# A change to a kernel

A Trainium2 kernel in raw Bass for eight cores. Each change is traced through the code before it is run; then its result is given, and at the end why.

## The inputs

From the reference program:

~~~python
D_MODEL = 2048
BATCH = 1
SEQ = 256
DEPTH = 1
CHUNK = 64
Q_BLOCK = 128
EPS = 1e-6
MLA_HEADS = 8
MLA_NOPE = 128
MLA_ROPE = 64
MLA_V = 128
MLA_Q_LORA = 512
MLA_KV_LORA = 512
ROPE_THETA = 10000.0
MLA_WIDTH = MLA_HEADS * MLA_V
POOL_WINDOWS = (2, 4, 8, 16)
POOL_GROUPS = 4
POOL_GROUP_W = 256
POOL_WIDTH = POOL_GROUPS * POOL_GROUP_W
GLA_HEADS = 4
GLA_DK = 128
GLA_DV = 256
GLA_GATE_RANK = 16
GLA_GATE_TAU = 16.0
GLA_QK_WIDTH = GLA_HEADS * GLA_DK
GLA_WIDTH = GLA_HEADS * GLA_DV
N_BRANCH = 3
BRANCH_WIDTH = 1024
SPLIT_SIZES = (MLA_Q_LORA, MLA_KV_LORA, MLA_ROPE, MLA_WIDTH,
               POOL_WIDTH, POOL_WIDTH,
               GLA_QK_WIDTH, GLA_QK_WIDTH, GLA_WIDTH,
               GLA_GATE_RANK, GLA_WIDTH,
               N_BRANCH * D_MODEL)
N_IN = sum(SPLIT_SIZES)
kernel_name = "hybrid_mla_pool_gla_gated_merge"
_drawn_inputs = setup_inputs
def setup_inputs(seed: int = 0) -> dict:
    key = jax.random.key(seed)
    ks = jax.random.split(key, 16)
    f32 = jnp.float32
    def nrm(k, shape, fan_in):
        return jax.random.normal(k, shape, f32) * (fan_in ** -0.5)
    def gain(k, shape):
        return 1.0 + 0.02 * jax.random.normal(k, shape, f32)
    return {
        "x": jax.random.normal(ks[0], (BATCH, SEQ, D_MODEL), f32),
        "positions": jnp.broadcast_to(jnp.arange(SEQ, dtype=jnp.int32)[None, :], (BATCH, SEQ)),
        "norm_g": gain(ks[1], (DEPTH, D_MODEL)),
        "w_in": nrm(ks[2], (DEPTH, D_MODEL, N_IN), D_MODEL),
        "b_merge": 0.02 * jax.random.normal(ks[3], (DEPTH, N_BRANCH, D_MODEL), f32),
        "mla_q_norm": gain(ks[4], (DEPTH, MLA_Q_LORA)),
        "mla_kv_norm": gain(ks[5], (DEPTH, MLA_KV_LORA)),
        "mla_w_uq": nrm(ks[6], (DEPTH, MLA_Q_LORA, MLA_HEADS * (MLA_NOPE + MLA_ROPE)), MLA_Q_LORA),
        "mla_w_ukv": nrm(ks[7], (DEPTH, MLA_KV_LORA, MLA_HEADS * (MLA_NOPE + MLA_V)), MLA_KV_LORA),
        "pool_w": nrm(ks[8], (DEPTH, POOL_GROUPS, POOL_GROUP_W, POOL_GROUP_W), POOL_GROUP_W),
        "pool_scale": gain(ks[9], (DEPTH, POOL_WIDTH)),
        "gla_w_gate": nrm(ks[10], (DEPTH, GLA_GATE_RANK, GLA_QK_WIDTH), GLA_GATE_RANK),
        "gla_b_gate": 0.02 * jax.random.normal(ks[11], (DEPTH, GLA_QK_WIDTH), f32),
        "gla_norm": gain(ks[12], (DEPTH, GLA_WIDTH)),
        "w_branch": nrm(ks[13], (DEPTH, N_BRANCH, BRANCH_WIDTH, D_MODEL), BRANCH_WIDTH),
        "w_out": nrm(ks[14], (DEPTH, D_MODEL, D_MODEL), D_MODEL),
        "final_norm": gain(ks[15], (D_MODEL,)),
    }
def setup_inputs(seed=0):
    import zlib
    import numpy as np
    out = dict(_drawn_inputs(seed))
    spreads = {}
    factors = {'norm_g': 3.685,
     'b_merge': 8.0,
     'mla_q_norm': 50.145,
     'mla_kv_norm': 48.646,
     'pool_scale': 95.559,
     'gla_b_gate': 41.222,
     'gla_norm': 200.0,
     'final_norm': 20.689}
    for name, (base, spread) in spreads.items():
        noise = np.random.default_rng([zlib.crc32(name.encode()), seed]).standard_normal(out[name].shape)
        drawn = base * np.exp(spread * noise) if base else spread * noise
        out[name] = __import__('jax').numpy.asarray(drawn.astype(out[name].dtype))
    for name, factor in factors.items():
        out[name] = (out[name] * factor).astype(out[name].dtype)
    return out
~~~

## The kernel

This version passes the check below. Parts that the changes do not touch are left out, as marked.

~~~python
from contextlib import ExitStack
import numpy as np
import concourse.bass as bass
from concourse import mybir
from concourse.alu_op_type import AluOpType as ALU
ACT = mybir.ActivationFunctionType
F32 = mybir.dt.float32
I32 = mybir.dt.int32
AX_X = mybir.AxisListType.X
CORES = 8
P = 128
D = 2048
SEQ = 256
TB = SEQ // P
OWN = SEQ // CORES
G4 = P // OWN
CHUNK = 64
EPS = 1e-6
HEADS, NOPE, ROPE, DV = 8, 128, 64, 128
HALF = ROPE // 2
QW = NOPE + ROPE
LORA = 512
G_HEADS, G_DK, G_DV, G_RANK, G_TAU = 4, 128, 256, 16, 16.0
WINDOWS = (2, 4, 8, 16)
GROUPS = 4
WIDTH = 1024
NEG = -1e30
KT = D // P
LT = LORA // P
NCOL = 512
SMALL = ROPE + G_RANK
C_Q, C_KV, C_KROPE, C_ZA = 0, LORA, 2 * LORA, 2 * LORA + ROPE
C_UB = C_ZA + WIDTH
C_ZB = C_UB + WIDTH
C_QC = C_ZB + WIDTH
C_VC = C_QC + 2 * LORA
C_LR = C_VC + WIDTH
C_ZC = C_LR + G_RANK
C_GATES = C_ZC + WIDTH
RING = 22528
LANDINGS = 16
PAIRED = ("branch0", "branch1", "branch2", "out")
W_COLS = C_VC - C_ZA
G_COLS = WIDTH + 3 * D
W_UB, W_ZB, W_Q, W_K = C_UB - C_ZA, C_ZB - C_ZA, C_QC - C_ZA, C_QC + LORA - C_ZA
G_GATES = WIDTH
SLOTS = {"lat": (4, 4, 2 * LORA), "w": (KT, 1, W_COLS), "g": (KT, 1, G_COLS), "vc": (8, 2, WIDTH), "uq": (4, 1, HEADS * QW),
         "uk": (1, HEADS, LORA), "uv": (2, 2, WIDTH), "pool": (1, 2 * GROUPS, 256), "out": (7, 2, D), "last": (2, 1, D)}
for _n in range(3):
    SLOTS[f"branch{_n}"] = (4, 2, D)
def _all(name):
    return [(name, k) for k in range(SLOTS[name][0])]
def _some(name, first, end):
    return [(name, k) for k in range(first, end)]
STREAM = (_all("lat") + _some("w", 0, 3) + _all("uq") + _some("w", 3, 5) + _all("uk") + _some("w", 5, KT) + _some("g", 0, 2) + _all("pool")
          + _some("g", 2, 3) + _all("uv") + _some("g", 3, KT) + [s for name in ("vc", "branch1", "branch0", "branch2", "out", "last") for s in _all(name)])
AT = {slot: n for n, slot in enumerate(STREAM)}
def ring_places():
    sizes = [SLOTS[name][1] * SLOTS[name][2] for name, _ in STREAM]
    places, room_after, head = [], [], 0
    for s, size in enumerate(sizes):
        if head + size > RING:
            head = 0
        older = [n for n in range(s) if places[n] < head + size and head < places[n] + sizes[n]]
        room_after.append(max(older[-1] + 1 if older else 0, s - LANDINGS + 1, 0))
        places.append(head)
        head += size
    return places, room_after
PLACE, ROOM_AFTER = ring_places()
K_ID, K_FREQ, K_CAUSAL = 0, P, P + HALF
K_BAND = K_CAUSAL + TB * OWN
K_END = K_BAND + P
R_BIAS, R_FNORM, R_POOL, R_GLA = 0, 3 * NCOL, 4 * NCOL, 4 * NCOL + 256
R_END = R_GLA + 256
M_RNE = 12582912.0
TWO_PI = 2 * np.pi
def _top(x, bits):
    m, e = np.frexp(x)
    return float(np.ldexp(np.round(np.ldexp(m, bits)), int(e) - bits))
# ... lines 80 to 82 left out
TURNS = []
# ... lines 84 to 87 left out
def token_order(core):
    return (np.arange(SEQ) + (core + 1) * OWN) % SEQ
def shape_constants(core):
    c = np.zeros((P, K_END), np.float32)
# ... lines 92 to 94 left out
    tok = token_order(core)
    own = tok[-OWN:]
    causal = (tok[:, None] <= own[None, :]).astype(np.float32)
    c[:, K_CAUSAL:K_CAUSAL + TB * OWN] = causal.reshape(TB, P, OWN).transpose(1, 0, 2).reshape(P, TB * OWN)
    near = tok[P:]
    for g, w in enumerate(WINDOWS):
        count = np.minimum(own + 1, w).astype(np.float32)
        inside = (near[:, None] <= own[None, :]) & (near[:, None] > own[None, :] - w)
        c[:, K_BAND + g * OWN:K_BAND + (g + 1) * OWN] = inside / count[None, :] - (near[:, None] == own[None, :])
    return c
def chunk_mask(core):
    tok = token_order(core)
    return np.where(tok // CHUNK <= tok[-1] // CHUNK, 0.0, NEG).astype(np.float32)[None]
def trunk_kernel(nc, x, positions, consts, mask, rows, spread, gains, gate_w, small_w, w_in, mla_w_uq, mla_w_ukT, mla_w_uv,
                 pool_w, w_branch, w_out, out):
    w_in_d = w_in.rearrange("(t p) n -> p t n", p=P)
    source = {
        "lat": w_in_d[:, :, 0:2 * LORA], "w": w_in_d[:, :, C_ZA:C_VC], "g": w_in_d[:, :, C_ZC:C_ZC + G_COLS], "vc": w_in_d[:, :, C_VC:C_VC + WIDTH],
        "uq": mla_w_uq.rearrange("(t p) n -> p t n", p=P),
        "uk": mla_w_ukT, "uv": mla_w_uv.rearrange("(t p) n -> p t n", p=P),
        "pool": pool_w.rearrange("g (t p) n -> p (g t) n", p=P), "out": w_out.rearrange("(k p t) n -> p k (t n)", p=P, t=2),
        "last": w_out[D - 2 * P:D, :].rearrange("(p t) n -> p t n", t=2),
    }
    for n in range(3):
        source[f"branch{n}"] = w_branch[n].rearrange("(k p t) n -> p k (t n)", p=P, t=2)
    with ExitStack() as ctx:
        def sb(name, shape, dt=F32):
            return ctx.enter_context(nc.sbuf_tensor(name, shape, dt))[tuple(slice(None) for _ in shape)]
        def sem(name):
            return ctx.enter_context(nc.semaphore(name))
# ... lines 125 to 132 left out
        glaT = h_all[:, 0:KT * P].rearrange("p (k t) -> p k t", k=KT)
# ... lines 134 to 136 left out
        q_lat, q_latT, mix_latT, soft = (head_mem[:, n * WIDTH:(n + 1) * WIDTH] for n in range(4))
# ... lines 138 to 140 left out
        mix_latT = mix_latT.rearrange("p (k q) -> p k q", k=LT)
# ... lines 142 to 152 left out
        N_ANG = 3 * HALF
# ... lines 154 to 170 left out
        za, zb, zc = sb("za", [P, 256]), sb("zb", [P, 256]), sb("zc", [P, 256])
        pooled, pooledT = sb("pooled", [P, 256]), sb("pooledT", [P, 2, P])
        lr_tok = pooled[:, 0:TB * G_RANK].rearrange("p (b r) -> p b r", b=TB)
        ya, yb, yc = sb("ya", [P, 256]), sb("yb", [P, 256]), sb("yc", [P, 256])
        yaT, ybT, ycT = sb("yaT", [P, 2, P]), sb("ybT", [P, 2, P]), sb("ycT", [P, 2, P])
# ... lines 176 to 191 left out
        peak, neg_peak, row_sum, row_inv = stat[:, 12:14], stat[:, 14:16], stat[:, 16:18], stat[:, 18:20]
# ... lines 193 to 196 left out
        bank = [ctx.enter_context(nc.psum_tensor(f"bank{k}", [P, NCOL], F32))[:, :] for k in range(8)]
        slot_landed = [sem(f"slot_landed{k}") for k in range(LANDINGS)]
        x_landed = [sem(f"x_landed{k}") for k in range(TB)]
        slot_used, const_landed, rows_landed = (sem("slot_used"), sem("const_landed"), sem("rows_landed"))
# ... lines 201 to 206 left out
        pool_mixed, poolT_done, za_done, zb_silu = (sem("pool_mixed"), sem("poolT_done"), sem("za_done"), sem("zb_silu"))
        zb_done, zc_silu, zc_done, angle_step = (sem("zb_done"), sem("zc_silu"), sem("zc_done"), sem("angle_step"))
# ... lines 209 to 219 left out
        lat_mixed, mix_latT_done, scores_ready = (sem("lat_mixed"), sem("mix_latT_done"), sem("scores_ready"))
        scores_done, peak_done, probs_done, inv_done = (sem("scores_done"), sem("peak_done"), sem("probs_done"), sem("inv_done"))
        probs_turned, probsT_done, ya_done = (sem("probs_turned"), sem("probsT_done"), sem("ya_done"))
        ya_turned, yaT_done, pooled_done = (sem("ya_turned"), sem("yaT_done"), sem("pooled_done"))
        pooled_turned, pooledT_done, yb_done = (sem("pooled_turned"), sem("pooledT_done"), sem("yb_done"))
        yb_turned, ybT_done, qc_done, k_dec_done = (sem("yb_turned"), sem("ybT_done"), sem("qc_done"), sem("k_dec_done"))
        qc_turned, q_dec_done, coef_ready, coef_done = (sem("qc_turned"), sem("q_dec_done"), sem("coef_ready"), sem("coef_done"))
        gla_mixed, glaT_done, o_ssq, o_ms, o_rstd = (sem("gla_mixed"), sem("glaT_done"), sem("o_ssq"), sem("o_ms"), sem("o_rstd"))
# ... lines 228 to 232 left out
        lr_turned = sem("lr_turned")
        def group(j):
            return slice(j * OWN, (j + 1) * OWN)
        MERGE_ORDER = (1, 0, 2)
        KR_BANKS = (3, 6)
        K_BANKS, QC_BANK = (3, 6), 7
        ZC_BANK, GATE_BANKS = 4, (5, 6, 7)
        LINEAR_BANK = 3
        VC_BANK, YC_BANK, OUT_BANK = 0, 4, 5
        BRANCH_BANK = (1, 2, 3)
        block = ctx.enter_context(nc.Block())
        @block.sync
        def _(sp):
# ... lines 246 to 248 left out
            for s, (name, k) in enumerate(STREAM):
                n, kts, cols = SLOTS[name]
                if ROOM_AFTER[s]:
                    sp.wait_ge(slot_used, ROOM_AFTER[s])
                dst, src = ring[:, PLACE[s]:PLACE[s] + kts * cols], source[name]
                if name in PAIRED:
# ... lines 255 to 261 left out
        def _(pe):
            mm = nc.tensor.matmul
            def slot(name, k):
                n, kts, cols = SLOTS[name]
                s = AT[name, k]
                pe.wait_ge(slot_landed[s % LANDINGS], 16 * (s // LANDINGS + 1))
                return ring[:, PLACE[s]:PLACE[s] + kts * cols].rearrange("p (t n) -> p t n", t=kts)
            def project_slot(name, k, dst, width, stationary, opened=False):
                n, kts, cols = SLOTS[name]
                w = slot(name, k)
                for t in range(kts):
                    kt = k * kts + t
                    for j in range(G4):
                        last = mm(dst[group(j), 0:width], stationary(kt, j), w[:, t, j * width:(j + 1) * width],
                                  start=kt == 0 and not opened, stop=kt == n * kts - 1)
                last.then_inc(slot_used, 1)
            def project(name, dst, width, stationary, opened=False):
                for k in range(SLOTS[name][0]):
                    project_slot(name, k, dst, width, stationary, opened)
            def own(kt, j):
                return h_own[:, kt, :]
# ... lines 283 to 299 left out
            def spread_rows(n):
                if n:
                    pe.wait_ge(rows_copied, n)
                mm(bank[7], spread_in, row_in[:, n * NCOL:(n + 1) * NCOL], start=True, stop=True).then_inc(rows_spread, 1)
# ... lines 304 to 307 left out
            for kt in range(KT):
# ... lines 309 to 318 left out
                if kt % 4 == 3:
                    last.then_inc(slot_used, 1)
                if kt < R_END // NCOL:
                    spread_rows(kt)
            def gates_and_pool(kt, w):
                first, end = kt == 0, kt == KT - 1
                w_z = w[:, 0:W_Q].rearrange("p (s n) -> p s n", s=3)
                for j in range(G4):
                    mm(bank[4][group(j), :].rearrange("p (s n) -> p s n", s=2), h_own[:, kt, :], w_z[:, 0:3:2, j * 256:(j + 1) * 256],
                       start=first, stop=end)
                for j in range(G4):
                    mm(bank[5][group(j), 0:256], poolT[:, kt, group(j)], w_z[:, 1, j * 256:(j + 1) * 256], start=first, stop=end)
            def linear_qk(kt, w):
                first, end = kt == 0, kt == KT - 1
                for h in range(G_HEADS):
                    mm(bank[QC_BANK][group(h), 0:G_DK], h_own[:, kt, :], w[:, W_Q + h * G_DK:W_Q + (h + 1) * G_DK], start=first, stop=end)
                for h in range(G_HEADS):
                    last = mm(bank[K_BANKS[h // 2]][:, h % 2 * SEQ:(h % 2 + 1) * SEQ], w[:, W_K + h * G_DK:W_K + (h + 1) * G_DK], hT[:, kt, :],
                              start=False, stop=end and h % 2 == 1)
                last.then_inc(slot_used, 1)
            def wide(first_kt, end_kt):
                for kt in range(first_kt, end_kt):
                    w = slot("w", kt)[:, 0]
                    gates_and_pool(kt, w)
                    linear_qk(kt, w)
            def turn(dst, src, ready, at, done):
                pe.wait_ge(ready, at)
                for n in range(2):
                    last = nc.tensor.transpose(dst[:, n * P:(n + 1) * P], src.rearrange("p (c t) -> p t c", t=2)[:, n], ident)
                last.then_inc(done, 1)
            def gates_and_zc(first_kt, end_kt):
                for kt in range(first_kt, end_kt):
                    first, end = kt == 0, kt == KT - 1
                    w = slot("g", kt)[:, 0]
                    for j in range(G4):
                        mm(bank[ZC_BANK][group(j), 0:256], h_own[:, kt, :], w[:, j * 256:(j + 1) * 256], start=first, stop=end)
                    for n in range(3):
                        for j in range(G4):
                            at = G_GATES + n * D + j * NCOL
                            last = mm(bank[GATE_BANKS[n]][group(j), :], h_own[:, kt, :], w[:, at:at + NCOL], start=first, stop=end)
                    last.then_inc(slot_used, 1)
            w = slot("w", 0)[:, 0]
            gates_and_pool(0, w)
# ... lines 362 to 393 left out
            pe.wait_ge(krT_done, 1)
            project("uq", bank[0], 2 * QW, lambda kt, j: cqT[:, kt, :])
            wide(3, 4)
            pe.wait_ge(lrT_done, 1)
# ... lines 398 to 404 left out
            pe.wait_ge(qT_done, 2)
            w = slot("uk", 0)
            for m in range(2):
                for j in range(G4):
                    last = mm(bank[m][group(j), :], qnT[:, m, group(j)], w[:, 2 * j + m, :], start=True, stop=True)
            last.then_inc(slot_used, 1)
            wide(5, 6)
            for m in range(2):
                pe.wait_ge((q_lat_low, q_lat_high)[m], 1)
                for kt in range(LT):
                    last = nc.tensor.transpose(bank[(2, 0)[m]][:, kt * P:(kt + 1) * P], q_lat[:, m, kt * P:(kt + 1) * P], ident)
                last.then_inc(q_lat_turned, 1)
            wide(6, KT)
            pe.wait_ge(q_latT_low, 1)
            pe.wait_ge(q_latT_high, 1)
            pe.wait_ge(mask_landed, 16)
            pe.wait_ge(ones_set, 1)
            for m in range(2):
                part = slice(m * SEQ, (m + 1) * SEQ)
                for kt in range(LT):
                    for j in range(G4):
                        mm(bank[1][group(j), part], q_latT[:, m, kt, group(j)], ckvT[:, kt, :], start=kt == 0, stop=False)
                for j in range(G4):
                    mm(bank[1][group(j), part], qrT[:, m, group(j)], krT, start=False, stop=False)
                for j in range(G4):
                    last = mm(bank[1][group(j), part], ones[0:1, 0:OWN], mask_row, start=False, stop=True)
            last.then_inc(scores_ready, 1)
            pe.wait_ge(za_done, 1)
            pe.wait_ge(zb_silu, 1)
            pe.wait_ge(pooled_done, 1)
            pe.wait_ge(k_copied, 2)
            pe.wait_ge(qc_done, 1)
            gates_and_zc(0, 1)
            for n in range(2):
                last = nc.tensor.transpose(bank[LINEAR_BANK][:, n * P:(n + 1) * P], pooled[:, n * P:(n + 1) * P], ident)
            last.then_inc(pooled_turned, 1)
            pe.wait_ge(probs_done, 2)
            for tb in range(TB):
                for m in range(2):
                    n = TB * tb + m
                    last = nc.tensor.transpose(bank[2][:, n * P:(n + 1) * P], probs[:, m, tb * P:(tb + 1) * P], ident)
            last.then_inc(probs_turned, 1)
            gates_and_zc(1, 2)
            pe.wait_ge(pooledT_done, 1)
            w = slot("pool", 0)
            for kt in range(2):
                for g in range(GROUPS):
                    last = mm(bank[LINEAR_BANK][group(g), 0:256], pooledT[:, kt, group(g)], w[:, 2 * g + kt, :], start=kt == 0, stop=kt == 1)
            last.then_inc(slot_used, 1)
            pe.wait_ge(probsT_done, 1)
            for n in range(2):
                for m in range(2):
                    kt = 2 * n + m
                    for tb in range(TB):
                        last = mm(bank[n][:, m * 2 * P:(m + 1) * 2 * P], c_tok[:, tb, kt * P:(kt + 1) * P],
                                  probsT[:, tb].rearrange("p m q -> p (m q)"), start=tb == 0, stop=tb == TB - 1)
                last.then_inc(lat_mixed, 1)
            gates_and_zc(2, 3)
            turn(bank[LINEAR_BANK], yb, yb_done, 1, yb_turned)
            pe.wait_ge(mix_latT_done, 2)
            w = [slot("uv", k) for k in range(2)]
            for m in range(2):
                for kt in range(LT):
                    for j in range(G4):
                        h = 2 * j + m
                        last = mm(bank[2][group(j), m * DV:(m + 1) * DV], mix_latT[:, kt, m * P + j * OWN:m * P + (j + 1) * OWN],
                                  w[kt // 2][:, kt % 2, h * DV:(h + 1) * DV], start=kt == 0, stop=kt == LT - 1)
            last.then_inc(slot_used, 2)
            gates_and_zc(3, 4)
            turn(bank[0], ya, ya_done, 2, ya_turned)
            pe.wait_ge(ybT_done, 1)
            pe.wait_ge(gate_w_landed, 16)
            def logits(h):
                mm(bank[LINEAR_BANK][:, h % 2 * SEQ:(h % 2 + 1) * SEQ], w_gate[:, h * G_DK:(h + 1) * G_DK], lrT,
                   start=True, stop=True).then_inc(logit_ready, 1)
            logits(0)
            logits(1)
            gates_and_zc(4, 5)
            pe.wait_ge(logit_done, 2)
            logits(2)
            logits(3)
            gates_and_zc(5, 7)
            pe.wait_ge(logit_done, G_HEADS)
            nc.tensor.transpose(bank[LINEAR_BANK][:, 0:P], qc_tok, ident).then_inc(qc_turned, 1)
            gates_and_zc(7, 8)
            pe.wait_ge(q_dec_done, 1)
            pe.wait_ge(k_dec_done, G_HEADS)
            for tb in range(TB):
                for h in range(G_HEADS):
                    last = mm(bank[LINEAR_BANK][:, tb * P + h * OWN:tb * P + (h + 1) * OWN], k_dec[:, h, tb * P:(tb + 1) * P], q_dec[:, h, :],
                              start=True, stop=True)
            last.then_inc(coef_ready, 1)
            gates_and_zc(8, 9)
            pe.wait_ge(coef_done, 1)
            for q in range(4):
                if q:
                    pe.wait_ge(glaT_done, q)
                for n in range(4):
                    kt = 4 * q + n
                    for tb in range(TB):
                        last = mm(bank[LINEAR_BANK][:, n * P:(n + 1) * P], x_tok[:, tb, kt * P:(kt + 1) * P], coefT[:, tb, :],
                                  start=tb == 0, stop=tb == TB - 1)
                last.then_inc(gla_mixed, 1)
                gates_and_zc(9 + q, 10 + q)
            gates_and_zc(13, KT)
            def branch(turn_no, yT, first_slot, end_slot):
                name = f"branch{MERGE_ORDER[turn_no]}"
                for k in range(first_slot, end_slot):
                    project_slot(name, k, bank[BRANCH_BANK[turn_no]], NCOL, lambda kt, j: yT[:, kt % 2, group(kt // 2)])
            pe.wait_ge(yaT_done, 1)
            pe.wait_ge(glaT_done, 4)
            project("vc", bank[VC_BANK], 256, lambda kt, j: glaT[:, kt, group(j)])
            branch(0, ybT, 0, 4)
            pe.wait_ge(zc_silu, 1)
            branch(1, yaT, 0, 2)
            turn(bank[YC_BANK], yc, yc_done, 1, yc_turned)
            branch(1, yaT, 2, 4)
            pe.wait_ge(ycT_done, 1)
            branch(2, ycT, 0, 4)
            pe.wait_ge(bias_added, 3)
            pe.wait_ge(merged_done, 3)
            for j in range(G4):
                rows_ = slice(P - OWN, P)
                mm(bank[OUT_BANK][group(j), :], ident[rows_, rows_], x_tok[rows_, TB - 1, j * NCOL:(j + 1) * NCOL], start=True, stop=False)
            for n in range(4):
                last = nc.tensor.transpose(bank[2 + n // 2][:, n % 2 * P:(n % 2 + 1) * P],
                                           merged.rearrange("p (h c t) -> p h t c", h=2, t=2)[:, n // 2, n % 2], ident)
# ... lines 532 to 535 left out
            for k in range(SLOTS["out"][0]):
                w = slot("out", k)
                for t in range(2):
                    kt = 2 * k + t
                    for j in range(G4):
                        last = mm(bank[OUT_BANK][group(j), :], mT[:, kt % 4, group(kt // 4)], w[:, t, j * NCOL:(j + 1) * NCOL], start=False, stop=False)
                last.then_inc(slot_used, 1)
            for t in range(2):
                w = slot("last", t)
                kt = KT - 2 + t
                for j in range(G4):
                    last = mm(bank[OUT_BANK][group(j), :], mT[:, kt % 4, group(kt // 4)], w[:, 0, j * NCOL:(j + 1) * NCOL], start=False, stop=t == 1)
                last.then_inc(slot_used, 1)
            pe.wait_ge(f_ssq, 1)
            mm(bank[0][:, 0:1], token_sum, ssq_f, start=True, stop=True).then_inc(f_summed, 1)
        def used(name):
            return AT[name, SLOTS[name][0] - 1] + 1
        @block.scalar
        def _(act):
# ... lines 555 to 567 left out
            act.wait_ge(gains_landed, 16)
            for a in range(0, KT // 2, 2):
                act.wait_ge(xT_ready, a + 1)
                for n in range(2):
                    kt = 2 * a + n
                    fn(hT[:, kt, :], bank[a % 3][:, n * SEQ:(n + 1) * SEQ], ACT.Copy, scale=g_norm[:, kt:kt + 1]).then_inc(hT_even, 1)
            for n in range(R_END // NCOL):
                act.wait_ge(rows_spread, n + 1)
                fn(row_all[:, n * NCOL:(n + 1) * NCOL], bank[7], ACT.Copy).then_inc(rows_copied, 1)
            act.wait_ge(angle_done, 2)
            fn(trig.rearrange("p c n -> p (c n)"), trig.rearrange("p c n -> p (c n)"), ACT.Sin).then_inc(trig_done, 1)
            act.wait_ge(slot_used, used("lat"))
            for tb in range(TB):
                if tb:
# ... lines 582 to 585 left out
            act.wait_ge(kr_turned, 1)
            fn(krT, bank[0][0:ROPE, 0:SEQ], ACT.Copy).then_inc(krT_done, 1)
            act.wait_ge(lr_turned, 1)
            fn(lrT, bank[2][0:G_RANK, 0:SEQ], ACT.Copy).then_inc(lrT_done, 1)
            act.wait_ge(slot_used, used("uq"))
            fn(q_tok.rearrange("p m n -> p (m n)"), bank[0][:, 0:2 * QW], ACT.Copy).then_inc(q_done, 1)
            act.wait_ge(q_turned, 1)
            fn(qnT.rearrange("p m t -> p (m t)"), bank[1][:, 0:2 * P], ACT.Copy).then_inc(qT_done, 1)
            fn(qrT.rearrange("p m t -> p (m t)"), bank[1][0:ROPE, 2 * P:4 * P], ACT.Copy).then_inc(qT_done, 1)
            act.wait_ge(slot_used, used("uk"))
            fn(q_lat[:, 0, :], bank[0], ACT.Copy).then_inc(q_lat_low, 1)
            act.wait_ge(q_lat_turned, 1)
            fn(q_latT[:, 0].rearrange("p k q -> p (k q)"), bank[2], ACT.Copy).then_inc(q_latT_low, 1)
            act.wait_ge(slot_used, used("w"))
            fn(za, bank[4][:, 0:256], ACT.Silu).then_inc(za_done, 1)
            fn(zb, bank[4][:, 256:512], ACT.Silu).then_inc(zb_silu, 1)
            fn(pooled, bank[5][:, 0:256], ACT.Copy).then_inc(pooled_done, 1)
            fn(qc_tok, bank[QC_BANK][:, 0:G_DK], ACT.Copy).then_inc(qc_done, 1)
            act.wait_ge(peak_done, 1)
            scale = float(QW) ** -0.5
            for m in range(2):
                fn(probs[:, m, :], bank[1][:, m * SEQ:(m + 1) * SEQ], ACT.Exp, bias=neg_peak[:, m:m + 1], scale=scale, accum_out=row_sum[:, m:m + 1]).then_inc(probs_done, 1)
            act.wait_ge(probs_turned, 1)
            fn(probsT.rearrange("p b m q -> p (b m q)"), bank[2], ACT.Copy).then_inc(probsT_done, 1)
            act.wait_ge(yb_turned, 1)
            fn(ybT.rearrange("p n t -> p (n t)"), bank[LINEAR_BANK][:, 0:256], ACT.Copy).then_inc(ybT_done, 1)
            act.wait_ge(ya_turned, 1)
            fn(yaT.rearrange("p n t -> p (n t)"), bank[0][:, 0:256], ACT.Copy).then_inc(yaT_done, 1)
            act.wait_ge(soft_arg, 1)
            fn(soft, soft, ACT.Exp).then_inc(soft_exp, 1)
            act.wait_ge(soft_exp, 1)
            fn(soft, soft, ACT.Ln, bias=1.0).then_inc(soft_log, 1)
            act.wait_ge(scanned, G_HEADS)
            act.wait_ge(b_end_done, 1)
            act.wait_ge(neg_b_done, 1)
            for h in range(G_HEADS):
                fn(k_decay[:, h, :], bcum[:, h, :], ACT.Exp, scale=-1.0 / G_TAU, bias=b_end[:, h:h + 1]).then_inc(k_decay_done, 1)
            for h in range(G_HEADS):
                fn(q_dec[:, h, :], bcum[:, h, SEQ - OWN:SEQ], ACT.Exp, scale=1.0 / G_TAU, bias=neg_b_end[:, h:h + 1]).then_inc(q_decay_done, 1)
            act.wait_ge(slot_used, used("g"))
            fn(zc, bank[ZC_BANK][:, 0:256], ACT.Silu).then_inc(zc_silu, 1)
            for n in range(3):
                act.wait_ge(bias_added, n + 1)
                fn(gates[n], gates[n], ACT.Tanh, scale=0.5).then_inc(gate_done, 1)
            act.wait_ge(slot_used, used("vc"))
            fn(junk[:, 0:G_DV], bank[VC_BANK][:, 0:G_DV], ACT.Square, accum_out=ssq_o).then_inc(o_ssq, 1)
            act.wait_ge(yc_turned, 1)
            fn(ycT.rearrange("p n t -> p (n t)"), bank[YC_BANK][:, 0:256], ACT.Copy).then_inc(ycT_done, 1)
            act.wait_ge(merged_turned, 1)
            fn(mergedT[:, 0:256], bank[2][:, 0:256], ACT.Copy, scale=0.5).then_inc(mergedT_done, 1)
            act.wait_ge(slot_used, used("last"))
            fn(junk, bank[OUT_BANK], ACT.Square, accum_out=ssq_f).then_inc(f_ssq, 1)
            act.wait_ge(f_gained, 1)
            act.wait_ge(f_rstd, 1)
            fn(y_out[:, 256:512], y_gained[:, 256:512], ACT.Copy, scale=rstd_f).then_inc(y_high_done, 1)
            act.wait_ge(y_high_done, 1)
            act.dma_start(out[:, 256:512], y_out[:, 256:512]).then_inc(stored, 16)
        @block.vector
        def _(dve):
            v = nc.vector
# ... lines 646 to 654 left out
            dve.wait_ge(gains_landed, 16)
            for a in range(1, KT // 2, 2):
                dve.wait_ge(xT_ready, a + 1)
                for n in range(2):
                    kt = 2 * a + n
                    v.tensor_scalar(hT[:, kt, :], bank[a % 3][:, n * SEQ:(n + 1) * SEQ], g_norm[:, kt:kt + 1], None, ALU.mult).then_inc(hT_odd, 1)
            dve.wait_ge(hT_even, KT // 2)
            dve.wait_ge(hT_odd, KT // 2)
            v.tensor_copy(h_own, hT[:, :, SEQ - OWN:SEQ]).then_inc(own_copied, 1)
            v.tensor_reduce(same_token, ident.rearrange("p (j t) -> p t j", j=G4), AX_X, ALU.add).then_inc(same_done, 1)
            dve.wait_ge(same_done, 1)
            v.tensor_copy(token_sum.rearrange("p (j t) -> p j t", j=G4), same_token.unsqueeze(1).broadcast_to([P, G4, OWN])).then_inc(token_sum_done, 1)
            def gained(dst, src, gains_):
                n = gains_.shape[1]
                return v.tensor_tensor(dst, src.rearrange("p (k t) -> p k t", k=n), gains_.unsqueeze(2).broadcast_to(list(dst.shape)), ALU.mult)
# ... lines 670 to 672 left out
            def rotate(src, cos, sin, dst, done, n):
                v.tensor_tensor(rope_a, src, cos, ALU.mult).then_inc(rope_part, 1)
                v.tensor_tensor(rope_b, src, sin, ALU.mult).then_inc(rope_part, 1)
                dve.wait_ge(rope_part, 2 * n + 2)
                v.tensor_tensor(dst[:, :, 0, :], rope_a[:, :, 0, :], rope_b[:, :, 1, :], ALU.subtract).then_inc(done, 1)
                v.tensor_tensor(dst[:, :, 1, :], rope_a[:, :, 1, :], rope_b[:, :, 0, :], ALU.add).then_inc(done, 1)
            dve.wait_ge(slot_used, used("lat"))
            for tb in range(TB):
                v.tensor_copy(kr_tok[:, tb, :], bank[KR_BANKS[tb]][:, 0:ROPE]).then_inc(kr_done, 1)
# ... lines 682 to 702 left out
            rotate(q_tok[:, :, NOPE:QW].rearrange("p m (s f) -> p m s f", s=2), own_trig[0], own_trig[1], q_rope, q_rope_done, 1)
            dve.wait_ge(slot_used, used("uk"))
            v.tensor_copy(q_lat[:, 1, :], bank[1]).then_inc(q_lat_high, 1)
            dve.wait_ge(q_lat_turned, 2)
            v.tensor_copy(q_latT[:, 1].rearrange("p k q -> p (k q)"), bank[0]).then_inc(q_latT_high, 1)
            dve.wait_ge(slot_used, used("w"))
            for n in range(2):
                v.tensor_copy(k_dec[:, 2 * n:2 * n + 2, :], bank[K_BANKS[n]].rearrange("p (h t) -> p h t", h=2)).then_inc(k_copied, 1)
            dve.wait_ge(scores_ready, 1)
            v.tensor_reduce(peak, bank[1].rearrange("p (m t) -> p m t", m=2), AX_X, ALU.max).then_inc(scores_done, 1)
            dve.wait_ge(scores_done, 1)
            v.tensor_scalar(neg_peak, peak, -(float(QW) ** -0.5), None, ALU.mult).then_inc(peak_done, 1)
            dve.wait_ge(pooled_turned, 1)
            v.tensor_copy(pooledT.rearrange("p n t -> p (n t)"), bank[LINEAR_BANK][:, 0:256]).then_inc(pooledT_done, 1)
            dve.wait_ge(probs_done, 2)
            v.reciprocal(row_inv, row_sum).then_inc(inv_done, 1)
            dve.wait_ge(zb_done, 1)
            dve.wait_ge(slot_used, used("pool"))
            v.tensor_tensor(yb, bank[LINEAR_BANK][:, 0:256], zb, ALU.mult).then_inc(yb_done, 1)
            for n in range(2):
                dve.wait_ge(lat_mixed, n + 1)
                gained(mix_latT[:, 2 * n:2 * n + 2, :], bank[n], g_kv[:, 2 * n:2 * n + 2]).then_inc(mix_latT_done, 1)
            dve.wait_ge(slot_used, used("uv"))
            dve.wait_ge(inv_done, 1)
            dve.wait_ge(za_done, 1)
            for m in range(2):
                part = slice(m * DV, (m + 1) * DV)
                v.scalar_tensor_tensor(out=ya[:, part], in0=bank[2][:, part], scalar=row_inv[:, m:m + 1], in1=za[:, part],
                                       op0=ALU.mult, op1=ALU.mult).then_inc(ya_done, 1)
            for h in range(G_HEADS):
                dve.wait_ge(logit_ready, h // 2 * 2 + 2)
                v.tensor_scalar(logit[:, h, :], bank[LINEAR_BANK][:, h % 2 * SEQ:(h % 2 + 1) * SEQ], b_gate[:, h:h + 1], None, ALU.add).then_inc(logit_done, 1)
            dve.wait_ge(logit_done, G_HEADS)
            all_logits = logit.rearrange("p h t -> p (h t)")
            v.scalar_tensor_tensor(out=soft, in0=all_logits, scalar=-1.0, in1=all_logits, op0=ALU.mult, op1=ALU.min).then_inc(soft_arg, 1)
            dve.wait_ge(soft_log, 1)
            v.scalar_tensor_tensor(out=all_logits, in0=all_logits, scalar=0.0, in1=soft, op0=ALU.min, op1=ALU.subtract).then_inc(log_a_done, 1)
            dve.wait_ge(log_a_done, 1)
            dve.wait_ge(ones_set, 1)
            for h in range(G_HEADS):
                v.tensor_tensor_scan(bcum[:, h, :], ones, logit[:, h, :], 0.0, ALU.mult, ALU.add).then_inc(scanned, 1)
            dve.wait_ge(scanned, G_HEADS)
            v.tensor_scalar(b_end, bcum[:, :, SEQ - OWN - 1], 1.0 / G_TAU, None, ALU.mult).then_inc(b_end_done, 1)
            v.tensor_scalar(neg_b_end, bcum[:, :, SEQ - OWN - 1], -1.0 / G_TAU, None, ALU.mult).then_inc(neg_b_done, 1)
            dve.wait_ge(k_copied, 2)
            dve.wait_ge(k_decay_done, G_HEADS)
            for h in range(G_HEADS):
                v.tensor_tensor(k_dec[:, h, :], k_dec[:, h, :], k_decay[:, h, :], ALU.mult).then_inc(k_dec_done, 1)
            dve.wait_ge(qc_turned, 1)
            dve.wait_ge(q_decay_done, G_HEADS)
            v.scalar_tensor_tensor(out=q_dec, in0=bank[LINEAR_BANK][:, 0:P].rearrange("p (h t) -> p h t", h=G_HEADS), scalar=float(G_DK) ** -0.5,
                                   in1=q_dec, op0=ALU.mult, op1=ALU.mult).then_inc(q_dec_done, 1)
            dve.wait_ge(coef_ready, 1)
            dve.wait_ge(causal_done, TB)
            v.tensor_tensor(coefT.rearrange("p b (h i) -> p b h i", h=G_HEADS), bank[LINEAR_BANK][:, 0:TB * P].rearrange("p (b h i) -> p b h i", b=TB, h=G_HEADS),
                            causal_norm.unsqueeze(2).broadcast_to([P, TB, G_HEADS, OWN]), ALU.mult).then_inc(coef_done, 1)
            for q in range(4):
                dve.wait_ge(gla_mixed, q + 1)
                gained(glaT[:, 4 * q:4 * q + 4, :], bank[LINEAR_BANK], g_norm[:, 4 * q:4 * q + 4]).then_inc(glaT_done, 1)
            dve.wait_ge(slot_used, used("g"))
            for n in range(3):
                v.tensor_tensor(gates[n], bank[GATE_BANKS[n]], row_all[:, R_BIAS + n * NCOL:R_BIAS + (n + 1) * NCOL], ALU.add).then_inc(bias_added, 1)
            def gate_branch(turn_no):
                n = MERGE_ORDER[turn_no]
                dve.wait_ge(gate_done, n + 1)
                dve.wait_ge(slot_used, used(f"branch{n}"))
                dst = gates[n] if turn_no else merged
                v.scalar_tensor_tensor(out=dst, in0=gates[n], scalar=1.0, in1=bank[BRANCH_BANK[turn_no]], op0=ALU.add, op1=ALU.mult).then_inc(gated, 1)
                if turn_no == 0:
                    dve.wait_ge(gated, 1)
                    dve.sem_inc(merged_done, 1)
                else:
                    dve.wait_ge(gated, turn_no + 1)
                    v.tensor_tensor(merged, merged, gates[n], ALU.add).then_inc(merged_done, 1)
            gate_branch(0)
            dve.wait_ge(slot_used, used("vc"))
            dve.wait_ge(o_rstd, 1)
            dve.wait_ge(zc_done, 1)
            v.scalar_tensor_tensor(out=yc, in0=bank[VC_BANK][:, 0:G_DV], scalar=rstd_o, in1=zc, op0=ALU.mult, op1=ALU.mult).then_inc(yc_done, 1)
            gate_branch(1)
            gate_branch(2)
# ... lines 784 to 792 left out
        @block.gpsimd
        def _(pool):
            g = nc.gpsimd
            g.memset(minus_half, -0.5).then_inc(pool_const, 1)
            pool.wait_ge(pool_const, 1)
            def inv_root(dst, ssq, of, ready, at, mid, at_mid, done):
                n = ssq.shape[1]
                pool.wait_ge(ready, at)
                g.tensor_scalar(ms_tmp[:, 0:n], ssq, 1.0 / of, EPS, ALU.mult, ALU.add).then_inc(mid, 1)
                pool.wait_ge(mid, at_mid)
                g.tensor_tensor(dst, ms_tmp[:, 0:n], minus_half[:, 0:n], ALU.pow).then_inc(done, 1)
            inv_root(rstd_x, ssq_x, D, x_ssq, 2, x_ms, 1, x_rstd)
            count = [0]
            def step(ins):
                count[0] += 1
                ins.then_inc(angle_step, 1)
                pool.wait_ge(angle_step, count[0])
            def ts(o, i0, s0, s1, op0, op1=None):
                if op1 is None:
                    step(g.tensor_scalar(o, i0, s0, None, op0))
                else:
                    step(g.tensor_scalar(o, i0, s0, s1, op0, op1))
            def tt(o, i0, i1, op):
                step(g.tensor_tensor(o, i0, i1, op))
            _, a, part, t, r, turns = ang
            pool.wait_ge(pos_landed, 16)
            pool.wait_ge(const_landed, 16)
            step(g.tensor_copy(pos_f[:, 0:3], pos))
            for n in range(3):
                ts(a[:, n * HALF:(n + 1) * HALF], freq, pos_f[:, n:n + 1], None, ALU.mult)
            step(g.memset(turns, 0.0))
            for scale, top, low in TURNS:
                ts(part, a, 1.0 / scale, M_RNE, ALU.mult, ALU.add)
                ts(part, part, M_RNE, None, ALU.subtract)
                ts(t, part, -scale, None, ALU.mult)
                tt(a, a, t, ALU.add)
                ts(t, part, top, None, ALU.mult)
                ts(r, t, M_RNE, None, ALU.add)
                ts(r, r, M_RNE, None, ALU.subtract)
                tt(t, t, r, ALU.subtract)
                tt(turns, turns, t, ALU.add)
                ts(t, part, low, None, ALU.mult)
                tt(turns, turns, t, ALU.add)
            def reduce(v):
                ts(part, v, 1.0 / TWO_PI, M_RNE, ALU.mult, ALU.add)
                ts(part, part, M_RNE, None, ALU.subtract)
                for p_i in (PI1, PI2, PI3):
                    ts(t, part, -p_i, None, ALU.mult)
                    tt(v, v, t, ALU.add)
# ... lines 842 to 854 left out
            inv_root(rstd_c, ssq_c, LORA, c_ssq, 2, c_ms, 1, c_rstd)
            pool.wait_ge(q_ms, 1)
            g.tensor_tensor(rstd_q, ms_q, minus_half[:, 0:1], ALU.pow).then_inc(q_rstd, 1)
            pool.wait_ge(zb_silu, 1)
            pool.wait_ge(rows_copied, 5)
            g.tensor_tensor(zb, zb, row_all[:, R_POOL:R_POOL + 256], ALU.mult).then_inc(zb_done, 1)
            pool.wait_ge(zc_silu, 1)
            g.tensor_tensor(zc, zc, row_all[:, R_GLA:R_GLA + 256], ALU.mult).then_inc(zc_done, 1)
            inv_root(rstd_o, ssq_o, G_DV, o_ssq, 1, o_ms, 1, o_rstd)
            pool.wait_ge(f_ms, 1)
            g.tensor_tensor(rstd_f, ms_f, minus_half[:, 0:1], ALU.pow).then_inc(f_rstd, 1)
def kernel(x, positions, norm_g, w_in, b_merge, mla_q_norm, mla_kv_norm, mla_w_uq, mla_w_ukv, pool_w, pool_scale,
# ... lines 867 to 869 left out
    def by_group(a):
        return np.asarray(a).reshape(G4, -1)
    def by_partition(a):
        return np.asarray(a).reshape(-1, P).T
# ... lines 874 to 894 left out
    for core in range(CORES):
        order = token_order(core)
        own = order[-OWN:]
        pos = np.concatenate([positions[order].reshape(TB, P), np.tile(positions[own], G4)[None]]).T
# ... lines 899 to 905 left out
    args = {n: nc.dram_tensor(f"{n}_dram", a.shape, mybir.dt.from_np(a.dtype), kind="ExternalInput").ap() for n, a in maps[0].items()}
    out = nc.dram_tensor("out_dram", (P, NCOL), F32, kind="ExternalOutput").ap()
# ... lines 908 to 912 left out
~~~

## The check

Each version is built for the chip and then run in the instruction-level simulator with its race detector on. The run must end, and the outputs must be finite and agree with the reference within bounds. A version can fail by a data race, a semaphore race, a deadlock, NaN or inf, wrong values, a read of memory that it has not written, or a refusal by the build. The simulator fills memory that was never written with NaN and refuses most reads of bytes that still belong to an earlier tile. The race detector takes semaphore waits and drains, with what follows from them, as order. Queue order serves between TensorE's matmuls and transposes, except in the row-tile case below; on another engine it does not order a compute instruction's write after an earlier compute instruction's read, whatever the distance. It also counts as data races, when nothing orders them, two engines on one PSUM bank and 32-partition quadrant, reads included; two matmuls from different row tiles of one tiling mode into one bank and quadrant; and two Pool instructions in which different Q7 cores both read or both write the same 16 partitions, the cores being counted from each operand's start partition. A wait on an engine's compute instruction covers its earlier compute instructions. Most reads of SBUF or PSUM bytes last written under another tensor's name are refused, padding included.

## Change 1, to the kernel above

~~~diff
--- before.py
+++ after.py
@@ -52,8 +52,8 @@
     return [(name, k) for k in range(SLOTS[name][0])]
 def _some(name, first, end):
     return [(name, k) for k in range(first, end)]
-STREAM = (_all("lat") + _some("w", 0, 3) + _all("uq") + _some("w", 3, 5) + _all("uk") + _some("w", 5, KT) + _some("g", 0, 2) + _all("pool")
-          + _some("g", 2, 3) + _all("uv") + _some("g", 3, KT) + [s for name in ("vc", "branch1", "branch0", "branch2", "out", "last") for s in _all(name)])
+STREAM = (_all("lat") + _some("w", 0, 3) + _all("uq") + _some("w", 3, 5) + _all("uk") + _some("w", 5, KT)
+          + [s for name in ("g", "pool", "uv", "vc", "branch1", "branch0", "branch2", "out", "last") for s in _all(name)])
 AT = {slot: n for n, slot in enumerate(STREAM)}
 def ring_places():
     sizes = [SLOTS[name][1] * SLOTS[name][2] for name, _ in STREAM]
@@ -445,12 +445,6 @@
                     last = nc.tensor.transpose(bank[2][:, n * P:(n + 1) * P], probs[:, m, tb * P:(tb + 1) * P], ident)
             last.then_inc(probs_turned, 1)
             gates_and_zc(1, 2)
-            pe.wait_ge(pooledT_done, 1)
-            w = slot("pool", 0)
-            for kt in range(2):
-                for g in range(GROUPS):
-                    last = mm(bank[LINEAR_BANK][group(g), 0:256], pooledT[:, kt, group(g)], w[:, 2 * g + kt, :], start=kt == 0, stop=kt == 1)
-            last.then_inc(slot_used, 1)
             pe.wait_ge(probsT_done, 1)
             for n in range(2):
                 for m in range(2):
@@ -459,20 +453,8 @@
                         last = mm(bank[n][:, m * 2 * P:(m + 1) * 2 * P], c_tok[:, tb, kt * P:(kt + 1) * P],
                                   probsT[:, tb].rearrange("p m q -> p (m q)"), start=tb == 0, stop=tb == TB - 1)
                 last.then_inc(lat_mixed, 1)
-            gates_and_zc(2, 3)
-            turn(bank[LINEAR_BANK], yb, yb_done, 1, yb_turned)
-            pe.wait_ge(mix_latT_done, 2)
-            w = [slot("uv", k) for k in range(2)]
-            for m in range(2):
-                for kt in range(LT):
-                    for j in range(G4):
-                        h = 2 * j + m
-                        last = mm(bank[2][group(j), m * DV:(m + 1) * DV], mix_latT[:, kt, m * P + j * OWN:m * P + (j + 1) * OWN],
-                                  w[kt // 2][:, kt % 2, h * DV:(h + 1) * DV], start=kt == 0, stop=kt == LT - 1)
-            last.then_inc(slot_used, 2)
-            gates_and_zc(3, 4)
-            turn(bank[0], ya, ya_done, 2, ya_turned)
-            pe.wait_ge(ybT_done, 1)
+            gates_and_zc(2, 4)
+            pe.wait_ge(pooledT_done, 1)
             pe.wait_ge(gate_w_landed, 16)
             def logits(h):
                 mm(bank[LINEAR_BANK][:, h % 2 * SEQ:(h % 2 + 1) * SEQ], w_gate[:, h * G_DK:(h + 1) * G_DK], lrT,
@@ -511,9 +493,31 @@
                 name = f"branch{MERGE_ORDER[turn_no]}"
                 for k in range(first_slot, end_slot):
                     project_slot(name, k, bank[BRANCH_BANK[turn_no]], NCOL, lambda kt, j: yT[:, kt % 2, group(kt // 2)])
+            pe.wait_ge(pooledT_done, 1)
+            w = slot("pool", 0)
+            for kt in range(2):
+                for g in range(GROUPS):
+                    last = mm(bank[LINEAR_BANK][group(g), 0:256], pooledT[:, kt, group(g)], w[:, 2 * g + kt, :], start=kt == 0, stop=kt == 1)
+            last.then_inc(slot_used, 1)
+            pe.wait_ge(mix_latT_done, 2)
+            w = [slot("uv", k) for k in range(2)]
+            for m in range(2):
+                for kt in range(LT):
+                    for j in range(G4):
+                        h = 2 * j + m
+                        last = mm(bank[2][group(j), m * DV:(m + 1) * DV], mix_latT[:, kt, m * P + j * OWN:m * P + (j + 1) * OWN],
+                                  w[kt // 2][:, kt % 2, h * DV:(h + 1) * DV], start=kt == 0, stop=kt == LT - 1)
+            last.then_inc(slot_used, 2)
+            def vc_slots(first, end):
+                for k in range(first, end):
+                    project_slot("vc", k, bank[VC_BANK], 256, lambda kt, j: glaT[:, kt, group(j)])
+            pe.wait_ge(glaT_done, 4)
+            vc_slots(0, 4)
+            turn(bank[LINEAR_BANK], yb, yb_done, 1, yb_turned)
+            turn(bank[1], ya, ya_done, 2, ya_turned)
+            vc_slots(4, 8)
+            pe.wait_ge(ybT_done, 1)
             pe.wait_ge(yaT_done, 1)
-            pe.wait_ge(glaT_done, 4)
-            project("vc", bank[VC_BANK], 256, lambda kt, j: glaT[:, kt, group(j)])
             branch(0, ybT, 0, 4)
             pe.wait_ge(zc_silu, 1)
             branch(1, yaT, 0, 2)
@@ -607,10 +611,6 @@
                 fn(probs[:, m, :], bank[1][:, m * SEQ:(m + 1) * SEQ], ACT.Exp, bias=neg_peak[:, m:m + 1], scale=scale, accum_out=row_sum[:, m:m + 1]).then_inc(probs_done, 1)
             act.wait_ge(probs_turned, 1)
             fn(probsT.rearrange("p b m q -> p (b m q)"), bank[2], ACT.Copy).then_inc(probsT_done, 1)
-            act.wait_ge(yb_turned, 1)
-            fn(ybT.rearrange("p n t -> p (n t)"), bank[LINEAR_BANK][:, 0:256], ACT.Copy).then_inc(ybT_done, 1)
-            act.wait_ge(ya_turned, 1)
-            fn(yaT.rearrange("p n t -> p (n t)"), bank[0][:, 0:256], ACT.Copy).then_inc(yaT_done, 1)
             act.wait_ge(soft_arg, 1)
             fn(soft, soft, ACT.Exp).then_inc(soft_exp, 1)
             act.wait_ge(soft_exp, 1)
@@ -627,6 +627,10 @@
             for n in range(3):
                 act.wait_ge(bias_added, n + 1)
                 fn(gates[n], gates[n], ACT.Tanh, scale=0.5).then_inc(gate_done, 1)
+            act.wait_ge(yb_turned, 1)
+            fn(ybT.rearrange("p n t -> p (n t)"), bank[LINEAR_BANK][:, 0:256], ACT.Copy).then_inc(ybT_done, 1)
+            act.wait_ge(ya_turned, 1)
+            fn(yaT.rearrange("p n t -> p (n t)"), bank[1][:, 0:256], ACT.Copy).then_inc(yaT_done, 1)
             act.wait_ge(slot_used, used("vc"))
             fn(junk[:, 0:G_DV], bank[VC_BANK][:, 0:G_DV], ACT.Square, accum_out=ssq_o).then_inc(o_ssq, 1)
             act.wait_ge(yc_turned, 1)
@@ -716,19 +720,9 @@
             v.tensor_copy(pooledT.rearrange("p n t -> p (n t)"), bank[LINEAR_BANK][:, 0:256]).then_inc(pooledT_done, 1)
             dve.wait_ge(probs_done, 2)
             v.reciprocal(row_inv, row_sum).then_inc(inv_done, 1)
-            dve.wait_ge(zb_done, 1)
-            dve.wait_ge(slot_used, used("pool"))
-            v.tensor_tensor(yb, bank[LINEAR_BANK][:, 0:256], zb, ALU.mult).then_inc(yb_done, 1)
             for n in range(2):
                 dve.wait_ge(lat_mixed, n + 1)
                 gained(mix_latT[:, 2 * n:2 * n + 2, :], bank[n], g_kv[:, 2 * n:2 * n + 2]).then_inc(mix_latT_done, 1)
-            dve.wait_ge(slot_used, used("uv"))
-            dve.wait_ge(inv_done, 1)
-            dve.wait_ge(za_done, 1)
-            for m in range(2):
-                part = slice(m * DV, (m + 1) * DV)
-                v.scalar_tensor_tensor(out=ya[:, part], in0=bank[2][:, part], scalar=row_inv[:, m:m + 1], in1=za[:, part],
-                                       op0=ALU.mult, op1=ALU.mult).then_inc(ya_done, 1)
             for h in range(G_HEADS):
                 dve.wait_ge(logit_ready, h // 2 * 2 + 2)
                 v.tensor_scalar(logit[:, h, :], bank[LINEAR_BANK][:, h % 2 * SEQ:(h % 2 + 1) * SEQ], b_gate[:, h:h + 1], None, ALU.add).then_inc(logit_done, 1)
@@ -762,6 +756,16 @@
             dve.wait_ge(slot_used, used("g"))
             for n in range(3):
                 v.tensor_tensor(gates[n], bank[GATE_BANKS[n]], row_all[:, R_BIAS + n * NCOL:R_BIAS + (n + 1) * NCOL], ALU.add).then_inc(bias_added, 1)
+            dve.wait_ge(zb_done, 1)
+            dve.wait_ge(slot_used, used("pool"))
+            v.tensor_tensor(yb, bank[LINEAR_BANK][:, 0:256], zb, ALU.mult).then_inc(yb_done, 1)
+            dve.wait_ge(slot_used, used("uv"))
+            dve.wait_ge(inv_done, 1)
+            dve.wait_ge(za_done, 1)
+            for m in range(2):
+                part = slice(m * DV, (m + 1) * DV)
+                v.scalar_tensor_tensor(out=ya[:, part], in0=bank[2][:, part], scalar=row_inv[:, m:m + 1], in1=za[:, part],
+                                       op0=ALU.mult, op1=ALU.mult).then_inc(ya_done, 1)
             def gate_branch(turn_no):
                 n = MERGE_ORDER[turn_no]
                 dve.wait_ge(gate_done, n + 1)
~~~

### Trace

1. Hunks in order.
 - STREAM: `g` 0..15 become contiguous, then `pool`, `uv`, `vc`, and so on. AT, PLACE, ROOM_AFTER and `used(...)` change with it.
 - PE: the pool matmuls (bank 3, `pooledT`, one `slot_used`) leave the place after `gates_and_zc(1, 2)`.
 - PE: the turn of `yb` (bank 3), the uv matmuls (bank 2) and the turn of `ya` (bank 0) leave. So do the waits `mix_latT_done` 2 and `ybT_done` 1. `gates_and_zc(2, 4)` and a wait on `pooledT_done` stand before the logits.
 - PE: after `gates_and_zc(13, KT)` come pool, uv, the `glaT_done` 4 wait, vc slots 0..3, the turn of `yb` into bank 3, the turn of `ya` into bank 1, vc slots 4..7, and waits for `ybT_done` and `yaT_done`.
 - ACT: the `ybT` and `yaT` copies move behind the Tanh loop; `yaT` now reads bank 1.
 - DVE: `yb` and `ya` move behind the three bias additions.

2. Stream against consumption. PE uses w up to 15, then g 0, 1, 2..3, 4, 5..6, 7, 8, 9..12, 13..15, then pool, uv 0 and 1 (one increment of 2), vc 0..7, branch1, branch0, branch2. This equals the new STREAM, so the n-th `slot_used` belongs to the n-th slot. Counting: lat 4, w 16, uq 4 and uk 1 make 25; g occupies 25..40, pool is 41, uv 42 and 43. `used("g")` is 41, `used("pool")` 42, `used("uv")` 44. Each is reached by the matching matmuls.

3. Does the ring block? A g slot is 7168 columns, so three take 21504 of 22528. Pool and uv are 2048 each. PE needs uv 0 and uv 1 together before it releases either, which would hang if uv 1 needed uv 0's bytes. Together with pool they take 6144 columns, so neither overlaps the other in one lap. Semaphore reuse is bounded by `s - LANDINGS + 1`: slot 42 waits for at least 27 uses, and slot 26, the last user of index 10, is then used. No cycle here.

4. Bank 3 on the way to the logits. `pooled_turned` is followed by DVE's copy into `pooledT`. PE then executes `pe.wait_ge(pooledT_done, 1)` ahead of `logits(0)`. The copy that reads bank 3 is complete, so removing the old `ybT_done` wait leaves nothing open there, since no `yb` turn precedes the logits any more.

5. Bank 3 at the end of the gla loop. The loop is:
 `if q: pe.wait_ge(glaT_done, q)`
 `last.then_inc(gla_mixed, 1)`
 - q = 0: no wait, matmuls into bank 3, `gla_mixed` 1.
 - q = 1: waits for `glaT_done` 1, writes bank 3, `gla_mixed` 2.
 - q = 3: waits for `glaT_done` 3, writes bank 3, `gla_mixed` 4, then `gates_and_zc(12, 13)`.
 DVE answers the last trip with `dve.wait_ge(gla_mixed, 4)` and `gained(glaT[:, 12:16, :], bank[LINEAR_BANK], ...)`, reading all 512 columns of bank 3 and then raising `glaT_done` to 4.
 What does PE do next to bank 3? After `gates_and_zc(13, KT)` it runs:
 `pe.wait_ge(pooledT_done, 1)`
 `w = slot("pool", 0)`
 `last = mm(bank[LINEAR_BANK][group(g), 0:256], pooledT..., start=kt == 0, ...)`
 The line `pe.wait_ge(glaT_done, 4)` comes only after pool and uv.

6. Can another wait order that read before the pool matmul? The candidates between the q = 3 matmuls and the pool matmul:
 - `pooledT_done` 1 was raised by DVE's copy much earlier, before `mix_latT`, the logits and all of `glaT`. A wait on it covers DVE's earlier instructions, not later ones.
 - `slot("g", 12..15)` and `slot("pool", 0)` wait for `slot_landed`, incremented by SP's DMAs. SP's stream waits are on `slot_used`, incremented by PE alone, so the chain returns to PE and never passes through DVE's read.
 - `gates_and_zc` itself has only the slot wait.
 The highest DVE value known to PE is therefore `glaT_done` 3. The fourth `gained` and the pool matmul are unordered, and columns 0:256 in all four quadrants are common to both. Four gate slots of matmuls lie between, but distance in time is no semaphore. The Trainium skill's PSUM page asks for semaphore guarding per bank and quadrant; a TensorE write with a VectorE read there is a collision. It would also replace the values that the fourth `gained` must read. In the version before the change, the next writer of bank 3 was branch 2, behind `glaT_done` 4, so this hole is new.

7. Remaining bank moves. uv into bank 2: its previous content was read by ACT for `probsT`, and PE waited `probsT_done` 1. vc into bank 0: its previous reader is `mix_latT` part 0, and `mix_latT_done` 2 is waited before uv. Turn of `ya` into bank 1: the second `mix_latT` read is covered by that wait too. Turn of `yb` into bank 3: `yb_done` 1 covers DVE's read of the pool result. Branch 0 writes bank 1 after `yaT_done`, branch 1 writes bank 2 after `ya_done` 2 (waited in the turn), and branch 2 writes bank 3 after `ybT_done`. These close.

8. Deadlock? DVE reaches `yb` after `used("g")` and the bias additions. It then needs `zb_done`, raised early by Pool, and slot 42, used by PE before any wait on late DVE work. PE's `glaT_done` 4 precedes that DVE part. ACT's Tanh needs `bias_added`, which precedes `yb`. ACT's `ybT` copy needs `yb_turned`, raised after vc 0..3, and PE asks for `ybT_done` only after vc 7. No loop.

9. Lifetime of `mix_latT`. It is a quarter of `head_mem`, and its PE reads now come after logits, scan and decays. Whether `logit`, `bcum` or `k_decay` share that quarter stands in left-out lines, so it stays undecided. `soft` is a different quarter. `row_inv`, `za` and `zb` show no printed later writer.

10. Weighing. The unordered pair in step 6 does not depend on timing: no printed semaphore path joins the fourth `glaT` read of bank 3 to the pool matmul. It also precedes the uv reads, where hidden sharing could show as wrong numbers. The expected first failure is a data race between VectorE's last `gained` read and TensorE's pool write on bank 3.

Verdict before the run: it fails with a data race (chance of passing: 4 in 100).

### Result

The version failed with a data race.

~~~text
PsumBankConflict: PSUM bank conflict (core 0): PE WRITE(bank3) and the earlier DVE READ(bank3) both use PSUM bank 3, partitions 0-31, and nothing orders them: the earlier instruction is DVE instruction #73 and engine PE is only synchronized with DVE instructions through #72.
Prior Instruction I-1713 : DVE TensorTensor wait:S[gla_mixed]>=4 out=[dt.float32@h_all_set+1536:[[4096, 128], [1, 512]]] in=[dt.float32@bank3_set:[[512, 128], [1, 512]], dt.float32@gain_set+12:[[28, 128], [1, 4], [0, 128]]] op=AluOpType.mult  update:S[glaT_done]++1
Current Instruction I-1153 :  PE Matmult wait:S[slot_landed9]>=48 out=[dt.float32@bank3_set:[[512, 32], [1, 256]]] in=[dt.float32@ring_set+14336:[[22528, 128], [1, 256]], dt.float32@pooledT_set:[[256, 128], [1, 32]]] start_tensor_calc=True stop_tensor_calc=False tile_size=(128, 32) tile_position=(0, 0) 
~~~

## Trying a fix

Steps 5 and 6 found it: DVE #73 is the fourth `gained`, reading bank 3 after `gla_mixed` 4; the PE write is the first pool matmul, and PE knows DVE only through #72, `glaT_done` 3. The repair places the `glaT_done` 4 wait ahead of the pool matmuls.

~~~diff
--- before.py
+++ after.py
@@ -495,4 +495,5 @@
                     project_slot(name, k, bank[BRANCH_BANK[turn_no]], NCOL, lambda kt, j: yT[:, kt % 2, group(kt // 2)])
             pe.wait_ge(pooledT_done, 1)
+            pe.wait_ge(glaT_done, 4)
             w = slot("pool", 0)
             for kt in range(2):
@@ -512,5 +513,4 @@
                 for k in range(first, end):
                     project_slot("vc", k, bank[VC_BANK], 256, lambda kt, j: glaT[:, kt, group(j)])
-            pe.wait_ge(glaT_done, 4)
             vc_slots(0, 4)
             turn(bank[LINEAR_BANK], yb, yb_done, 1, yb_turned)
~~~

The moved wait orders the last `gained` before the pool write, and still covers the vc reads of `glaT`. `gla_mixed` 4 is raised before PE reaches it, so no cycle arises. The other bank moves close as in step 7. The open risk is step 9: `mix_latT` now outlives the logits and decays, and a view in left-out lines likely shares its quarter of `head_mem`, which would give wrong values. Chance of passing: 42 in 100.

The patched version passed the check.

The run confirms that the moved `glaT_done` wait closes the pair and that no second fault fails the check; it was not run on a chip. The patch cures the fault. The pool and uv matmuls can no longer overlap the fourth `gained`; the late stream order stays. The forecast's likely shared quarter for `mix_latT` was a guess at left-out lines, and the wrong values it named did not appear.

## Why change 1 failed

Accesses to one PSUM bank and quadrant by two engines must be guarded by a semaphore, as the check and the Trainium skill's PSUM page require. Before the change, the pool matmuls ran ahead of the gla loop. The change put them behind it, ahead of the wait for `glaT_done` 4, while the loop itself waits only up to 3. On a chip an overlap raises a collision error and spoils the data. Four gate slots of matmuls lie between, so an actual overlap may be rare (not run).

The trace in hindsight. The forecast before the run was right, and by the real cause; steps 5 and 6 decided it.

Step 8 has one false number: DVE needs "slot 42". The pool slot is 41; 42 is the `slot_used` count. Its no-loop finding stands.

Step 9 rested on left-out lines. The patched version keeps the late uv reads of `mix_latT`, so the check finds no fault there, nor in the ring order, the bank moves of step 7 or the waits of step 8. For the chip these remain not run.

To carry over. When a matmul into a reused PSUM bank is moved behind a loop that hands that bank to another engine, check that something orders the writer after the read of the loop's last trip, such as a wait for that read's count. A loop that waits at the head for `q` does not by itself cover that last read.
